# A change to a kernel

A Trainium2 kernel in Tile. Each change is traced through the code before it is run; then its result is given, and at the end why.

## The inputs

From the reference program:

~~~python
D_MODEL = 1024
BATCH = 1
SEQ = 512
DEPTH = 2
CTX_LEN = 256
GRID_W = 64
HEAD_DIM = 64
FOURIER_W = 256
FOURIER_GROUPS = 4
ATTN_HEADS = 6
ATTN_KV_HEADS = 2
ATTN_GROUP = ATTN_HEADS // ATTN_KV_HEADS
ATTN_W = ATTN_HEADS * HEAD_DIM
KV_W = ATTN_KV_HEADS * HEAD_DIM
RWKV_HEADS = 6
RWKV_W = RWKV_HEADS * HEAD_DIM
MIX_W = FOURIER_W + ATTN_W + RWKV_W
WINDOW = 128
BLOCK = 128
ROPE_BASE = 10000.0
DECAY_LORA = 64
ICLR_LORA = 64
GATE_LORA = 128
CONV_W = 3
FFN_DIM = 2752
N_MOD = 9
NORM_EPS = 1e-6
GN_EPS = 64e-5
IN_WIDTHS = (FOURIER_W, ATTN_W, KV_W, KV_W, RWKV_W, RWKV_W, RWKV_W, DECAY_LORA, DECAY_LORA, ICLR_LORA, ICLR_LORA, GATE_LORA)
IN_W = FOURIER_W + ATTN_W + 2 * KV_W + 3 * RWKV_W + 2 * DECAY_LORA + 2 * ICLR_LORA + GATE_LORA
kernel_name = 'hybrid_fourier_swa_rwkv7_prefix_dit'
_drawn_inputs = setup_inputs
def setup_inputs(seed: int = 0) -> dict:
    key = jax.random.key(seed)
    ks = jax.random.split(key, 32)
    L, D, F = DEPTH, D_MODEL, FFN_DIM
    f32 = jnp.float32
    def nrm(i, shape, scale):
        return jax.random.normal(ks[i], shape, f32) * scale
    return {
        'x': nrm(0, (BATCH, SEQ, D), 1.0),
        'c': nrm(1, (BATCH, D), 1.0),
        'ctx': nrm(2, (BATCH, CTX_LEN, D), 1.0),
        'c_ctx': nrm(3, (D,), 1.0),
        'mod_w': nrm(4, (L, D, N_MOD * D), 0.5 * D ** -0.5),
        'mod_b': nrm(5, (L, N_MOD * D), 0.02),
        'norm_g': 1.0 + nrm(6, (L, 6, D), 0.05),
        'ffn1_wi': nrm(7, (L, D, 2 * F), D ** -0.5),
        'ffn1_wo': nrm(8, (L, F, D), F ** -0.5),
        'mix_w_in': nrm(9, (L, D, IN_W), D ** -0.5),
        'mix_w_out': nrm(10, (L, MIX_W, D), MIX_W ** -0.5),
        'attn_sink': nrm(11, (L, ATTN_HEADS), 0.5),
        'rwkv_conv': nrm(12, (L, CONV_W, 3 * RWKV_W), 0.2).at[:, CONV_W // 2].add(1.0),
        'rwkv_w0': jax.random.uniform(ks[13], (L, 2, RWKV_W), f32, -6.0, 1.0),
        'rwkv_w2': nrm(14, (L, 2, DECAY_LORA, RWKV_W), 0.1),
        'rwkv_a0': nrm(15, (L, 2, RWKV_W), 0.5),
        'rwkv_a2': nrm(16, (L, 2, ICLR_LORA, RWKV_W), 0.5 * ICLR_LORA ** -0.5),
        'rwkv_g2': nrm(17, (L, GATE_LORA, RWKV_W), GATE_LORA ** -0.5),
        'rwkv_k_k': 0.85 + nrm(18, (L, RWKV_W), 0.05),
        'rwkv_k_a': 1.0 + nrm(19, (L, RWKV_W), 0.05),
        'rwkv_r_k': nrm(20, (L, RWKV_HEADS, HEAD_DIM), 0.1),
        'rwkv_ln_g': 1.0 + nrm(21, (L, RWKV_W), 0.05),
        'rwkv_ln_b': nrm(22, (L, RWKV_W), 0.02),
        'ffn2_wi': nrm(23, (L, D, 2 * F), D ** -0.5),
        'ffn2_wo': nrm(24, (L, F, D), F ** -0.5),
    }
def setup_inputs(seed=0):
    import zlib
    import numpy as np
    out = dict(_drawn_inputs(seed))
    spreads = {}
    factors = {'attn_sink': 64.0,
     'rwkv_w2': 4.426,
     'rwkv_k_k': 15.117,
     'rwkv_k_a': 3.852,
     'rwkv_ln_g': 13.609,
     'rwkv_ln_b': 33.991}
    for name, (base, spread) in spreads.items():
        noise = np.random.default_rng([zlib.crc32(name.encode()), seed]).standard_normal(out[name].shape)
        drawn = base * np.exp(spread * noise) if base else spread * noise
        out[name] = jnp.asarray(drawn.astype(out[name].dtype))
    for name, factor in factors.items():
        out[name] = (out[name] * factor).astype(out[name].dtype)
    return out
~~~

## The kernel

This version passes the check below. Parts that the changes do not touch are left out, as marked.

~~~python
from contextlib import ExitStack
import numpy as np
import concourse.bass as bass
import concourse.tile as tile
from concourse import mybir
F32 = mybir.dt.float32
F32R = mybir.dt.float32r
BF = mybir.dt.bfloat16
AF = mybir.ActivationFunctionType
OP = mybir.AluOpType
AX = mybir.AxisListType
PS = bass.MemoryType.PSUM
DR = bass.MemoryType.DRAM
D, S, CL, DEPTH, FFN = 1024, 512, 256, 2, 2752
NT = S + CL
FT = [(i, min(128, FFN - i)) for i in range(0, FFN, 128)]
LAT = [("l", i) for i in range(4)]
CTX = [("c", i) for i in range(2)]
def r32(ap):
    return ap.bitcast(F32)
class Net:
    def __init__(self, ctx, tc, a, out):
        self.ctx, self.tc, self.nc, self.a, self.out = ctx, tc, tc.nc, a, out
        nc = self.nc
        P = lambda n, **k: ctx.enter_context(self.pool(n, **k))
# ... lines 26 to 28 left out
        self.dp = P("dram", bufs=1, space=DR)
        self.dma = nc.sync.dma_start
        cp = self.cp
        self.ident = self.const("ident", [128, 128])
        self.eps = cp.tile([128, 1], F32, name="eps")
# ... lines 34 to 40 left out
    marks = None
    def mark(self, label):
        if self.marks is not None:
            self.marks.append((label, self.nc.next_id()))
    def pool(self, name, bufs=1, **k):
        if k.get("space") != DR:
            k["reuse_waits"] = "tile"
        return self.tc.tile_pool(name=name, bufs=bufs, **k)
    def const(self, name, shape, key=None):
        t = self.cp.tile(shape, F32, name=name)
        self.dma(t, self.a[key or name])
        return t
    def layer_params(self, l):
        nc, a = self.nc, self.a
        st = self.xp.tile([128, 128], F32, name="prow", tag="prow", bufs=2)
# ... lines 56 to 62 left out
        ps = self.pst.tile([128, 512], F32, name="pm", tag="m")
        nc.tensor.transpose(ps[:, :128], st, self.ident)
        pc = self.cp.tile([128, 96], F32, name=f"pcol", bufs=2)
        nc.vector.tensor_copy(pc, ps[:, :96])
        return pc
    def cond(self):
        nc = self.nc
        rows = self.xp.tile([16, 128], F32, name="crow", tag="prow", bufs=2)
        self.dma(rows[0:8], self.a["c"][0].rearrange("(k p) -> k p", p=128))
        self.dma(rows[8:16], self.a["c_ctx"].rearrange("(k p) -> k p", p=128))
        sl = self.xp.tile([16, 128], F32, name="crow2", tag="prow", bufs=2)
        nc.scalar.activation(sl, rows, AF.Silu)
        ps = self.pst.tile([128, 512], F32, name="pm", tag="m")
        nc.tensor.transpose(ps[:, :16], sl, self.ident[:16, :16])
        cT = self.cp.tile([128, 16], F32, name="cT")
        nc.vector.tensor_copy(cT, ps[:, :16])
        self.cT = cT
        self.cTz = self.cp.tile([128, 8, 32], F32, name="cTz")
# ... lines 81 to 84 left out
    def mod_tiles(self, l):
        if l not in self.md:
            self.md[l] = [self.dp.tile([2, D], F32, name=f"md{l}_{m}") for m in range(9)]
            self.mcol[l] = self.cp.tile([128, 2, 9, 8], F32, name="mcol", bufs=2)
    def mod_steps(self, l, m, wp, pf):
        nc = self.nc
        self.mod_tiles(l)
        steps = []
        for h in range(2):
            cs = slice(m * D + h * 512, m * D + (h + 1) * 512)
            st = {}
            def part(q, cs=cs, st=st):
                self.mark('mod')
                w = wp.tile([128, 4, 512], F32, name="wmod", bufs=2)
                self.dma(w, self.a["mod_w"][l, q * 512:(q + 1) * 512, cs].rearrange("(k p) c -> p k c", p=128))
                if q == 0:
                    st["ps"] = pf([128, 512])
                for g in range(4):
                    r = slice(32 * g, 32 * g + 32)
                    nc.tensor.matmul(st["ps"][r], lhsT=self.cTz[:, 4 * q + g], rhs=w[:, g], start=(q == 0), stop=(q == 1),
                                     tile_position=(0, 32 * g))
            def total(h=h, cs=cs, st=st):
                self.mark('modt')
                acc = wp.tile([128, 512], F32, name="macc", bufs=1)
                nc.scalar.copy(acc, st["ps"])
                self.dma(acc[2:3], self.a["mod_b"][l:l + 1, cs])
                ps = pf([128, 512])
                if m in (2, 5, 8):
                    nc.tensor.matmul(ps[0:2], lhsT=self.sel4, rhs=acc, start=True, stop=True)
                    row = wp.tile([2, 512], F32, name="mrow", bufs=1)
                    nc.scalar.copy(row, ps[0:2])
                    self.dma(self.md[l][m][:, h * 512:(h + 1) * 512], row)
                else:
                    for s in range(4):
                        nc.tensor.matmul(ps[:, 2 * s:2 * s + 2], lhsT=acc[:, s * 128:(s + 1) * 128], rhs=self.sel4, start=True, stop=True)
                    nc.scalar.copy(self.mcol[l][:, :, m, 4 * h:4 * h + 4], ps[:, :8].rearrange("p (s t) -> p t s", t=2))
            steps += [lambda part=part: part(0), lambda part=part: part(1), total]
        return steps
    def mod(self, l, ms, stg):
        nc = self.nc
        self.mod_tiles(l)
        ps = self.pst.tile([128, 512], F32, name="pmod", tag="m")
        nch = 2 * len(ms)
        br = self.xp.tile([128, 512], F32, name="brow", tag="xn")
# ... lines 129 to 132 left out
        for kt in range(8):
            ts = []
            for m in ms:
                t = stg.tile([128, D], F32, name="stg", tag="stg")
# ... lines 137 to 142 left out
        mr = self.xp.tile([128, 512], F32, name="mrow", tag="mrow", bufs=1)
# ... lines 144 to 149 left out
        pt = self.pst.tile([128, 4, 128], F32, name="pmT", tag="m")
# ... lines 151 to 156 left out
    def norm_cols(self, l, n, m_shift, m_scale):
        nc = self.nc
        pc, mc = self.pcol[l], self.mcol[l]
        A = self.sp.tile([128, 2, 8], F32, name="acol", tag="acol", bufs=2)
        g = pc[:, n * 8:(n + 1) * 8]
        for s in range(2):
            nc.vector.scalar_tensor_tensor(A[:, s], mc[:, s, m_scale], 1.0, g, op0=OP.add, op1=OP.mult)
        return {"l": (A[:, 0], mc[:, 0, m_shift]), "c": (A[:, 1], mc[:, 1, m_shift])}
    def gate_row(self, l, n, m, s, half):
        nc = self.nc
        t = self.xp.tile([128, D], F32, name="grow" + s, tag="grow" + s, bufs=1)
        src = self.md[l][m][(0 if s == "l" else 1), :]
        self.dma(t, bass.AP(tensor=src.tensor, offset=src.offset, ap=[[0, 128], [1, D]]))
        gb = self.xp.tile([128, D], F32, name="xn", tag="xn")
        src = self.a["norm_g"][l, n]
        self.dma(gb, bass.AP(tensor=src.tensor, offset=src.offset, ap=[[0, 128], [1, D]]))
        nc.vector.scalar_tensor_tensor(t, t, half, gb, op0=OP.mult, op1=OP.mult)
        return t
    def rstd(self, x):
        nc = self.nc
        junk = self.xp.tile([128, D], BF, name="junk", tag="junk", bufs=1)
        ss = self.sp.tile([128, 1], F32, name="ss")
        nc.scalar.activation(junk, x, AF.Square, accum_out=ss)
        sd = self.sp.tile([128, 1], F32, name="sd")
        nc.scalar.activation(sd, ss, AF.Sqrt, bias=self.eps, scale=1.0 / D)
        rs = self.sp.tile([128, 1], F32, name="rs")
        nc.vector.reciprocal(rs, sd)
        return rs
    def new_h(self):
        self.hT = {}
        for s, n in (("l", S), ("c", CL)):
            for p in ("h", "o"):
                self.hT[s, p] = self.hp.tile([128, 8, n], F32R, name=f"h{s}{p}", tag=f"h{s}{p}")
        self.xn = {}
    def prenorm(self, t, x, cols):
# ... lines 192 to 194 left out
        xn = self.xp.tile([128, D], F32, name="xn", tag="xn")
# ... lines 196 to 199 left out
        A, B = cols[s]
        pair = [self.xn[s, i - 1], xn]
        n0 = (i - 1) * 128
        for k2 in range(4):
            ps = self.pst.tile([128, 2, 256], F32, name="ptr", tag="b")
# ... lines 205 to 208 left out
            for k in range(2):
                kt = 2 * k2 + k
                f = self.xp.tile([128, 256], F32, name="hf", tag="hf", bufs=2)
# ... lines 212 to 215 left out
    def load_x(self, t):
        x = self.xp.tile([128, D], F32, name="xt", tag="xt")
        self.dma(x, self.xsrc[t])
        return x
    def start_norm(self, toks, cols):
        self.new_h()
        for t in toks:
            self.prenorm(t, self.load_x(t), cols)
    def residual(self, t, o, grow, name):
        nc = self.nc
        rs = self.rstd(o)
        x = self.load_x(t)
        nc.vector.scalar_tensor_tensor(o, o, rs, grow, op0=OP.mult, op1=OP.mult)
        nc.vector.tensor_add(x, x, o)
        return x
    def keep_x(self, t, x, name):
        d = self.dp.tile([128, D], F32, name=f"{name}_{t[0]}{t[1]}")
        self.dma(d, x)
        self.xsrc[t] = d
    def split_w(self, src, shape, w=None):
        nc = self.nc
        p = shape[0]
        t = self.rp.tile([128] + shape[1:], F32, name="stg", tag="stg", bufs=self.ring[0])
        self.dma(t[:p], src)
        h = self.rp.tile([128] + shape[1:], F32R, name="wh", tag="wh", bufs=self.ring[1])
        o = self.rp.tile([128] + shape[1:], F32R, name="wo", tag="wo", bufs=self.ring[1])
        nc.scalar.copy(h[:p], t[:p])
        nc.vector.tensor_sub(o[:p], t[:p], r32(h[:p]))
        return h, o
    def ffn(self, l, wi, wo, toks, post, mods=()):
# ... lines 246 to 249 left out
        wo = wo[l]
        mods = list(mods)
        with self.pool("ffn", bufs=1) as fp, self.pool("ring", side="right") as rp:
            self.rp, self.ring = rp, (3, 6)
            acc = {t: fp.tile([128, D], F32, name=f"acc{t[0]}{t[1]}") for t in toks}
            hT = self.hT
            chunks = [FT[i:i + 4] for i in range(0, len(FT), 4)]
            for ci, ch in enumerate(chunks):
                g = []
                for c0, w in ch:
                    gw = self.split_w(wi[:, :, c0:c0 + w], [128, 8, w])
                    uw = self.split_w(wi[:, :, FFN + c0:FFN + c0 + w], [128, 8, w])
                    pg = self.pst.tile([128, 512], F32, name="pg", tag="a")
                    pu = self.pst.tile([128, 512], F32, name="pu", tag="a")
                    def prod(ps, ww, s):
                        n = 0
                        for kt in range(8):
                            for wp, hp in ((0, "h"), (0, "o"), (1, "h")):
                                nc.tensor.matmul(ps[:w], lhsT=ww[wp][:, kt, :w], rhs=hT[s, hp][:, kt, :],
                                                 start=(n == 0), stop=(n == 23))
                                n += 1
                    prod(pg, gw, "l")
                    prod(pu, uw, "l")
                    sg = fp.tile([128, NT], F32, name="sg", bufs=2)
# ... lines 274 to 276 left out
                    if ctxs:
                        n = NT
                        pc = self.pst.tile([128, 2, CL], F32, name="pc", tag="c")
# ... lines 280 to 283 left out
                    gh = fp.tile([128, NT], F32R, name="gh", bufs=4)
                    go = fp.tile([128, NT], F32R, name="go", bufs=4)
# ... lines 286 to 291 left out
                for t in toks:
                    t0 = t[1] * 128 + (S if t[0] == "c" else 0)
                    for hf in range(2):
                        cs = slice(hf * 512, hf * 512 + 512)
                        ps = self.pst.tile([128, 512], F32, name="po", tag="b")
# ... lines 297 to 308 left out
    def mixer(self, l, need_ctx):
        nc, tc, a = self.nc, self.tc, self.a
        self.l = l
        self.need_ctx = need_ctx
        win = a["mix_w_in"][l].rearrange("(k p) c -> p k c", p=128)
        hT = self.hT
        with self.pool("mixo", bufs=1) as mo:
            self.mo = mo
            self.sink = mo.tile([128, 2, 6], F32, name="sink")
# ... lines 318 to 320 left out
            w2t = [mo.tile([102, 384], F32, name=f"w2t{z}") for z in range(2)]
# ... lines 322 to 326 left out
            a2t = mo.tile([128, 384], F32, name="a2t")
            self.dma(a2t, a["rwkv_a2"][l].rearrange("z r c -> (z r) c"))
            g2t = mo.tile([128, 384], F32, name="g2t")
            self.dma(g2t, a["rwkv_g2"][l])
            oka = mo.tile([128, 3], F32, name="oka")
            pc = self.pcol[l]
            nc.vector.tensor_scalar(oka, pc[:, 84:87], -0.5, 1.0, op0=OP.mult, op1=OP.add)
            sel = mo.tile([128, 3, 6], F32, name="sel")
            self.dma(sel, a["sel"])
            tw = [mo.tile([(102, 65)[z], NT], F32, name=f"tw{z}") for z in range(2)]
            for z in range(2):
                nc.gpsimd.memset(tw[z][64:65], 1.0)
            za = mo.tile([128, NT], F32, name="za")
            self.zgd = self.dp.tile([128, NT], F32, name=f"zgd{l}")
            self.mixd = [self.dp.tile([128, NT], F32, name=f"mixd{l}_{i}") for i in range(8)]
            self.rw = dict(w2t=w2t, a2t=a2t, g2t=g2t, oka=oka, tw=tw, za=za, sel=sel)
            bones = mo.tile([128, 128], F32, name="bones")
            self.dma(bones, a["bones"])
            self.rkd = self.dp.tile([128, 6, NT], F32, name=f"rkd{l}")
            self.bvd = self.dp.tile([128, 3, NT], F32, name=f"bvd{l}")
            self.vtd = self.dp.tile([2, 64, 12, 3, 64], F32, name=f"vtd{l}")
            self.qd = self.dp.tile([128, 3, NT], F32, name=f"qd{l}")
            wm = mo.tile([128, 2, 128], F32, name="wm")
            self.dma(wm, a["wmask"])
            kf = mo.tile([128, NT], F32, name="kf")
            vt = mo.tile([128, 6, 128], F32, name="vt")
            self.att = (wm, kf, vt)
            with self.pool("ring", side="right") as rp, self.pool("psi", bufs=1, space=PS) as pi:
                self.rp, self.ring = rp, (3, 3)
                self.at = lambda shape, name="at": pi.tile(shape, F32, name=name, tag="at", bufs=5)
                def proj(c0, ctxs=True, lat=True):
                    pieces = c0 if isinstance(c0, list) else [(c0, 128)]
                    t = rp.tile([128, 8, 128], F32, name="stg", tag="stg", bufs=3)
# ... lines 360 to 363 left out
                    h = rp.tile([128, 8, 128], F32R, name="wh", tag="wh", bufs=3)
                    lo = rp.tile([128, 8, 128], F32R, name="wo", tag="wo", bufs=3)
# ... lines 366 to 368 left out
                    for s, n in (("l", S), ("c", CL)):
# ... lines 370 to 372 left out
                        ps = pi.tile([128, 512], F32, name="pi" + s, tag="pi" + s, bufs=2 if s == "l" else 1)
# ... lines 374 to 383 left out
                for z in range(2):
                    t = rp.tile([102, 384], F32, name="selT", bufs=1)
                    self.dma(t[96:102], a["selT"])
                    nc.gpsimd.tensor_mul(w2t[z][96:102], w2t[z][96:102], t[96:102])
                def unit_keys():
                    parts = ((0, 512), (512, 256))
                    ss = [self.at([128, 512]) for _ in parts]
                    for p in range(3):
                        sq = rp.tile([128, NT], F32, name="sqk", tag="t3", bufs=2)
# ... lines 393 to 400 left out
                def conv(i, cv, ctxs):
                    pl, pcx = proj(896 + 128 * i, ctxs=ctxs)
                    w = [pc[:, 48 + 9 * j + i:49 + 9 * j + i] for j in range(3)]
                    for ps, c in ((pl, cv[:, :S]), (pcx, cv[:, S:])):
                        if ps is None:
                            continue
                        nc.scalar.mul(c, ps, w[1])
                        nc.vector.scalar_tensor_tensor(c[:, 1:], ps[:, :-1], w[0], c[:, 1:], op0=OP.mult, op1=OP.add)
                        nc.vector.scalar_tensor_tensor(c[:, :-1], ps[:, 1:], w[2], c[:, :-1], op0=OP.mult, op1=OP.add)
                    return cv
                n = NT if need_ctx else S
                ck = []
                for p in range(3):
                    ck.append(conv(3 + p, rp.tile([128, NT], F32, name=f"ck{p}", bufs=1), True))
# ... lines 415 to 424 left out
                zg = rp.tile([128, NT], F32, name="zg", tag="t3", bufs=2)
# ... lines 426 to 432 left out
                for p in range(3):
                    r = conv(p, rp.tile([128, NT], F32, name="r", bufs=1), need_ctx)
                    self.dma(self.rkd[:, p, :n], r[:, :n])
                    v = conv(6 + p, rp.tile([128, NT], F32, name="v", bufs=1), True)
                    vk = rp.tile([128, 6, 2, 64], F32, name="vk", tag="t3", bufs=2)
# ... lines 438 to 453 left out
    def qkv(self, l, proj, need_ctx):
        self.mark('qkv')
        nc, at, rp = self.nc, self.at, self.rp
        wm, kf, vt = self.att
        cos = rp.tile([128, S], F32, name="cos", bufs=1)
        sin = rp.tile([128, S], F32, name="sin", bufs=1)
        perm = rp.tile([128, 128], F32, name="perm", bufs=1)
# ... lines 461 to 463 left out
        def rope(ps, dst):
            raw = rp.tile([128, S], F32, name="raw", bufs=2)
            nc.scalar.copy(raw, ps)
            p2 = at([128, S])
            nc.tensor.matmul(p2, lhsT=perm, rhs=raw, start=True, stop=True)
            nc.vector.tensor_mul(dst, raw, cos)
            nc.vector.tensor_mul(raw, p2, sin)
            nc.gpsimd.tensor_add(dst, dst, raw)
# ... lines 472 to 474 left out
        vf = rp.tile([128, NT], F32, name="vf", tag="t3", bufs=2)
# ... lines 476 to 478 left out
        for t0, n in ((0, 4), (4, 2)):
# ... lines 480 to 483 left out
        for i in range(3):
            pl, pcx = proj([(256 + 64 * i, 64), (256 + 64 * (3 + i), 64)], ctxs=need_ctx)
            q = rp.tile([128, NT], F32, name="q", tag="t3", bufs=2)
# ... lines 487 to 491 left out
    def attention(self, need_ctx, at):
# ... lines 493 to 495 left out
        def scores(b, i, kv):
# ... lines 497 to 503 left out
            if kv == 0:
                q = ap.tile([128, 128], F32, name="q", bufs=2)
# ... lines 506 to 508 left out
            den = ap.tile([128, 4], F32, name="den", bufs=2)
            mx = ap.tile([128, 3], F32, name="mx", bufs=2)
# ... lines 511 to 527 left out
            p = ap.tile([128, 640], F32, name="pr", bufs=2)
# ... lines 529 to 539 left out
        def outputs(b, i, kv):
# ... lines 541 to 543 left out
            pb = ap.tile([128, 640], F32, name="ptb", bufs=1)
            for j0 in range(0, len(kbs), 4):
                w = min(4, len(kbs) - j0)
                pt = at([128, 4, 128])
                for j in range(w):
                    nc.tensor.transpose(pt[:, j], p[:, (j0 + j) * 128:(j0 + j + 1) * 128], self.ident)
                (nc.scalar.copy if j0 else nc.vector.tensor_copy)(
                    pb[:, j0 * 128:(j0 + w) * 128], pt.rearrange("q a b -> q (a b)")[:, :w * 128])
            o = at([128, 128])
            for j, kb in enumerate(kbs):
                nc.tensor.matmul(o[r], lhsT=vt[:, kb, r], rhs=pb[:, j * 128:(j + 1) * 128],
                                 start=(j == 0), stop=(j == len(kbs) - 1))
            ob = ap.tile([128, 128], F32, name="ob", bufs=2)
            nc.scalar.copy(ob[r], o[r])
            self.dma(self.mixd[2 + i][r, b * 128:b * 128 + 128], ob[r])
        units = [(b, i, kv) for b in ((4, 5, 0, 1, 2, 3) if need_ctx else range(4)) for i in range(3) for kv in range(2)]
        for j, u in enumerate(units + [None]):
            if u:
                steps.append(lambda u=u: scores(*u))
            if j:
                steps.append(lambda u=units[j - 1]: outputs(*u))
        return steps
    def fourier(self, l, proj, need_ctx):
        self.mark('fou')
        nc, tc, at = self.nc, self.tc, self.at
        nt = 6 if need_ctx else 4
        with self.pool("fou", side="right") as fp:
            ch = fp.tile([128, 256], F32, name="chan")
            self.dma(ch, self.a["dftc"])
            tl = fp.tile([128, 2, 4, S], F32, name="dftl")
            self.dma(tl, self.a["dftl"])
            if need_ctx:
                tcx = fp.tile([128, 2, 2, CL], F32, name="dftx")
                self.dma(tcx, self.a["dftx"])
            for g in range(2):
                f = fp.tile([128, NT], F32, name="f", bufs=2)
# ... lines 580 to 583 left out
                zz = fp.tile([128, nt, 256], F32, name="zz")
# ... lines 585 to 589 left out
                for s, t0, n, tab in (("l", 0, 4, tl), ("c", 4, 2, None)):
# ... lines 591 to 597 left out
                    for t in range(n):
                        for cs in range(2):
                            nc.tensor.matmul(p[:, :w], lhsT=zz[:, t0 + t, cs * 128:(cs + 1) * 128], rhs=tab[:, cs, t],
                                             start=(k == 0), stop=(k == 2 * n - 1))
                            k += 1
                    o = fp.tile([128, 512], F32, name="fo", bufs=1)
                    nc.vector.tensor_copy(o[:, :w], p[:, :w])
                    self.dma(self.mixd[g][:, t0 * 128:t0 * 128 + w], o[:, :w])
    def rwkv(self, l, need_ctx):
        self.mark('rw')
        nc, tc, a = self.nc, self.tc, self.a
        R = self.rw
        tw, za, w2t, pc = R["tw"], R["za"], R["w2t"], self.pcol[l]
        kappa = float(np.exp(np.float64(-0.5)))
        with self.pool("rw", bufs=1) as rp, self.pool("psr", bufs=1, space=PS) as pp:
            pa = lambda shape: pp.tile(shape, F32, name="pa", tag="pa", bufs=2)
            pb = lambda shape: pp.tile(shape, F32, name="pb", tag="pb", bufs=2)
            pz = lambda shape: pp.tile(shape, F32, name="pz", tag="pz", bufs=1)
            at = lambda shape: pp.tile(shape, F32, name="at", tag="at", bufs=2)
            pf = lambda shape: pp.tile(shape, F32, name="pf", tag="pf", bufs=1)
            cst = {}
            for n, shape in (("tri", [128, 2, 128]), ("mkb", [128, 2, 64]), ("mka", [128, 2, 64]), ("mko", [128, 2, 64]),
                             ("cen", [128, 128])):
                cst[n] = rp.tile(shape, F32, name=n)
                self.dma(cst[n], a[n])
            sel = R["sel"]
            gneps = rp.tile([128, 1], F32, name="gneps")
            nc.vector.memset(gneps, 64e-5)
            hka = rp.tile([128, 3], F32, name="hka")
            nc.vector.tensor_scalar(hka, pc[:, 84:87], 0.5, None, op0=OP.mult)
            ha0 = rp.tile([128, 6], F32, name="ha0")
# ... lines 629 to 633 left out
            DX = [rp.tile([128, 12, 64], F32, name=f"DX{i}") for i in range(2)]
            for t in DX:
                nc.gpsimd.memset(t, 0.0)
            KIs = [rp.tile([128, 4, 128], F32, name=f"KI{i}") for i in range(2)]
# ... lines 638 to 641 left out
            def newZ(gi):
                if gi not in Z:
                    Z[gi] = rp.tile([128, 4, 3, 2, 64], F32, name="Z", bufs=2)
                return Z[gi]
            def stage_a(gi, z, t0, want_y):
                self.mark(f"A{gi}")
                W = 128 if want_y else 64
                MG = rp.tile([128, 3, 4, 2, 128], F32, name="MG", bufs=2)
                HB = self.hp.tile([128, 4096], F32, name="HB", tag=("hlh", "hlo")[gi % 2])
                BL, AA = (HB[:, i:i + 1536].rearrange("q (p c n) -> q p c n", p=3, c=4) for i in (0, 1536))
                LAB = HB[:, 3072:3840].rearrange("q (u n) -> q u n", n=64)
# ... lines 653 to 656 left out
                kr = rp.tile([128, 6, 256], F32, name="kr", bufs=2)
                self.dma(kr[:, i0:], self.rkd[:, i0:, t0:t0 + 256])
                sg = []
                for t in range(2):
                    ps = pa([128, 384])
                    mm(ps, tw[z][:65, t0 + t * 128:t0 + (t + 1) * 128], w2t[z][:65])
                    q = rp.tile([128, 384], F32, name="sg", bufs=2)
# ... lines 664 to 666 left out
                for p in range(3):
# ... lines 668 to 672 left out
                    ep = rp.tile([128, 4, 65], F32, name="ep", bufs=2)
                    em = rp.tile([128, 256], F32, name="em", bufs=2)
# ... lines 675 to 680 left out
                    kn = rp.tile([128, 256], F32, name="kn", bufs=2)
                    nc.vector.tensor_mul(kn, k, pn)
                    av = rp.tile([128, 256], F32, name="av", bufs=2)
# ... lines 684 to 689 left out
                    At = rp.tile([128, 4, 64], F32, name="At", bufs=2)
                    nc.vector.tensor_mul(At, c4(kn), ep[:, :, exc])
                    kd = rp.tile([128, 256], F32, name="kd", bufs=2)
# ... lines 693 to 695 left out
                    KI = KIs[p % 2]
                    Kt = KI[:, :, :64]
                    Bt = rp.tile([128, 4, 64], F32, name="Bt", bufs=2)
# ... lines 699 to 731 left out
            def stage_v(gi, t0):
                zt = newZ(gi)
                for h, rr in halves:
                    self.dma(zt[halves[1 - h][1], :, :, h, :], self.vtd[h, :, t0 // 64:t0 // 64 + 4])
            def stage_b(gi, z):
                self.mark(f"B{gi}")
                G = sets[gi]
                LAB = G["LAB"]
                HC = self.hp.tile([128, 2048], F32, name="HC", tag=("hch", "hco")[gi % 2])
                NM, Q = (HC[:, i:i + 768].rearrange("q (u n) -> q u n", n=64) for i in (0, 768))
                LB, XB = (HC[:96, i:i + 256].rearrange("q (t s) -> q t s", t=16) for i in (1536, 1792))
                nc.gpsimd.tensor_mul(NM, LAB, cst["mko"][:, z][:, None, :].to_broadcast([128, 12, 64]))
                blocks = [(hb, slice(hb * 16, hb * 16 + 16), slice(hb % 4 * 16, hb % 4 * 16 + 16)) for hb in range(8)]
                d0 = self.dp.tile([8, 12, 16, 16], F32, name=f"d0_{l}_{gi}")
                for hb, r, c in blocks:
                    self.dma(d0[hb].rearrange("u t s -> t u s"), LAB[r, :, c])
                self.dma(LB.rearrange("g t s -> g (t s)"), d0.rearrange("g u t s -> (g u) (t s)"))
                self.dma(XB.rearrange("p a b -> p (a b)"), a["eye16"])
                tmp = G["tmp"]
                e = nc.vector
                for k in range(15):
                    n, w = 15 - k, k + 1
                    if z == 0:
                        ro, co, i = slice(k + 1, 16), slice(0, w), k
                    else:
                        ro, co, i = slice(0, n), slice(n, 16), n
                    tv = tmp[:, :n * w].rearrange("p (a b) -> p a b", b=w)
                    e.tensor_mul(tv, LB[:, i, ro][:, :, None].to_broadcast([96, n, w]),
                                 XB[:, i, co][:, None, :].to_broadcast([96, n, w]))
                    e.tensor_add(XB[:, ro, co], XB[:, ro, co], tv)
                d1 = self.dp.tile([8, 12, 16, 16], F32, name=f"d1_{l}_{gi}")
                self.dma(d1.rearrange("g u a b -> (g u) (a b)"), XB.rearrange("p a b -> p (a b)"))
                X = DX[gi % 2]
                for hb, r, c in blocks:
                    self.dma(X[r, :, c], d1[hb].rearrange("u a b -> a u b"))
                G.update(NM=NM, Q=Q, D=X)
            def stage_c(gi, z, want_y):
                self.mark(f"C{gi}")
                G = sets[gi]
                MG, D, AA, BL, NM, Q = (G[n] for n in ("MG", "D", "AA", "BL", "NM", "Q"))
                W = 128 if want_y else 64
# ... lines 773 to 778 left out
                def prod(w, r, p):
                    ps = pb([128, 4, 128])
                    for c in range(4):
                        for h, rr in halves:
                            mm(ps[rr, c, :W], w[rr, 4 * p + c], r[rr, c, :W])
                    return ps[:, :, :W]
                U = {}
# ... lines 786 to 788 left out
                for it in range(3):
                    for p in range(3):
                        ps = prod(Q, U[p], p)
                        U[p] = rp.tile([128, 4, 128], F32, name="U", bufs=3)
# ... lines 793 to 800 left out
            def chain(gi, z, t0, want_y, more):
# ... lines 802 to 810 left out
                for si, c in enumerate(order):
# ... lines 812 to 817 left out
                    if si == 3:
                        carry[z] = rp.tile([128, 3, 64], F32, name=f"S{z}", bufs=1)
# ... lines 820 to 824 left out
                if want_y:
                    first = t0 not in ys
                    if first:
                        ys[t0] = rp.tile([128, 3, 256], F32, name="y", bufs=2)
# ... lines 829 to 839 left out
            def readout(gi, t0):
                self.mark('read')
                ts = slice(t0, t0 + 256)
                y = ys[t0]
                sq, bn = (sets[gi]["HB"][:, i:i + 768].rearrange("q (p n) -> q p n", p=3) for i in (0, 768))
                zg = rp.tile([128, 256], F32, name="zg", bufs=1)
                self.dma(zg, self.zgd[:, ts])
                self.dma(bn, self.bvd[:, :, ts])
                for p0, n in ((0, 2), (2, 1)):
                    ps = pz([128, 2, 256])
                    for p in range(n):
                        mm(ps[:, p], cst["cen"], y[:, p0 + p])
                    nc.scalar.activation(sq[:, p0:p0 + n], ps[:, :n], AF.Square)
                    nc.vector.tensor_copy(y[:, p0:p0 + n], ps[:, :n])
                ps = pz([128, 256])
                for p in range(3):
                    mm(ps[96:102], sel[:, p], sq[:, p], p == 0, p == 2)
                rs = rp.tile([102, 256], F32, name="rs", bufs=1)[96:102]
                nc.scalar.activation(rs, ps[96:102], AF.Sqrt, bias=gneps[96:102], scale=1.0 / 64)
                nc.vector.reciprocal(rs, rs)
                for p in range(3):
                    ps = pz([128, 2, 256])
                    mm(ps[:, 0], w2t[1][96:102, p * 128:(p + 1) * 128], rs)
                    mm(ps[:, 1], R["g2t"][:, p * 128:(p + 1) * 128], zg)
                    nc.vector.tensor_mul(sq[:, p], y[:, p], ps[:, 0])
                    nc.vector.scalar_tensor_tensor(sq[:, p], sq[:, p], pc[:, 90 + p:91 + p], bn[:, p], op0=OP.add, op1=OP.add)
                    nc.vector.tensor_mul(sq[:, p], sq[:, p], ps[:, 1])
                    self.dma(self.mixd[5 + p][:, ts], sq[:, p])
            groups = [(0, S, need_ctx, True), (1, S, need_ctx, True), (0, 0, True, True), (1, 256, True, True),
                      (0, 256, True, False), (1, 0, True, False)]
            def pre(gi):
                z, t0, wy, _ = groups[gi]
                stage_a(gi, z, t0, wy)
                stage_v(gi, t0)
                stage_b(gi, z)
            units = self.attention(need_ctx, at)
            done = {1: S, 4: 256, 5: 0}
            nu = len(units)
            extra = []
            for ll, ms in ((l, (5, 6, 7, 8)), (l + 1, range(5))):
                for m in ms:
                    if ll < DEPTH:
                        extra += self.mod_steps(ll, m, rp, pf)
            ne = len(extra)
            def fill(upto):
                while units and nu - len(units) < upto * nu:
                    units.pop(0)()
                    while extra and ne - len(extra) < ne * (nu - len(units)) / nu:
                        extra.pop(0)()
            fill(0.1)
            pre(0)
            fill(0.25)
            pre(1)
            for gi, (z, t0, wy, more) in enumerate(groups):
                fill((gi + 2) / 7)
                stage_c(gi, z, wy)
                chain(gi, z, t0, wy, more)
                if gi in done and (need_ctx or gi != 1):
                    readout(gi, done[gi])
                if gi + 2 < 6:
                    pre(gi + 2)
    def out_proj(self, l, need_ctx, post):
        self.mark('out')
        nc, tc = self.nc, self.tc
        n = NT if need_ctx else S
        wo = self.a["mix_w_out"][l]
        with self.pool("ring", side="right") as rp:
            gs, ws = [], []
            for k in range(8):
                t = rp.tile([128, D], F32, name="stg", tag="stg", bufs=2)
                if 2 <= k < 5:
                    i = k - 2
                    self.dma(t[0:64], wo[256 + 64 * i:320 + 64 * i])
                    self.dma(t[64:128], wo[448 + 64 * i:512 + 64 * i])
                else:
                    self.dma(t, wo[k * 128:(k + 1) * 128])
                wh = rp.tile([128, D], F32R, name=f"wh{k}")
                wl = rp.tile([128, D], F32R, name=f"wl{k}")
                nc.scalar.copy(wh, t)
                nc.vector.tensor_sub(wl, t, r32(wh))
                ws.append((wh, wl))
            for k in range(8):
                m = rp.tile([128, NT], F32, name="stg", tag="stg", bufs=2)
                self.dma(m[:, :n], self.mixd[k][:, :n])
                mh = rp.tile([128, NT], F32R, name=f"mh{k}")
                ml = rp.tile([128, NT], F32R, name=f"ml{k}")
                nc.scalar.copy(mh[:, :n], m[:, :n])
                nc.vector.tensor_sub(ml[:, :n], m[:, :n], r32(mh[:, :n]))
                gs.append((mh, ml))
            for t in LAT + (CTX if need_ctx else []):
                t0 = t[1] * 128 + (S if t[0] == "c" else 0)
                o = rp.tile([128, D], F32, name="o", bufs=1)
                for hf in range(2):
                    cs = slice(hf * 512, hf * 512 + 512)
                    ps = self.pst.tile([128, 512], F32, name="po", tag="a")
                    k = 0
                    for (mh, ml), (wh, wl) in zip(gs, ws):
                        for g, w in ((mh, wh), (ml, wh), (mh, wl)):
                            nc.tensor.matmul(ps, lhsT=g[:, t0:t0 + 128], rhs=w[:, cs], start=(k == 0), stop=(k == 23))
                            k += 1
                    nc.scalar.copy(o[:, cs], ps)
                post(t, o)
    def main(self):
        st = ExitStack()
        self.xp = st.enter_context(self.pool("x", bufs=2))
        ps = st.enter_context(self.pool("ps", bufs=1, space=PS))
        bufs = {"a": 4, "b": 2, "c": 1, "m": 1}
        class PT:
            def tile(self, shape, dt, name, tag):
                return ps.tile(shape, dt, name=name, tag=tag, bufs=bufs[tag])
        self.pst = PT()
        return st
    def stager(self, rp):
        net = self
        class R:
            def tile(self, shape, dt, name, tag):
                return rp.tile(shape, dt, name=name, tag=tag, bufs=net.ring[0])
        return R()
    def run(self, stop=None):
# ... lines 959 to 961 left out
        def grows(l, n, m, streams, half):
            for s in streams:
                self.grow[s] = self.gate_row(l, n, m, s, half)
        def mods(l, *ms):
            return lambda rp: self.mod(l, ms, self.stager(rp))
        def after(nxt, first):
            st = {}
            def post(t, o):
                x = self.residual(t, o, self.grow[t[0]], first)
                if stop == first:
                    d = self.out[0, t[1] * 128:(t[1] + 1) * 128, :]
                    if t[0] == "l":
                        self.dma(d, x)
                    return
                if nxt is None:
                    self.dma(self.out[0, t[1] * 128:(t[1] + 1) * 128, :], x)
                    return
                if not st:
                    self.new_h()
                    st["c"] = self.norm_cols(*nxt)
                if not (t[0] == "c" and first == f"x1_{DEPTH - 1}"):
                    self.keep_x(t, x, first)
                self.prenorm(t, x, st["c"])
            return post
        with self.main():
            self.cond()
            self.pcol[0] = self.layer_params(0)
            with self.pool("ms", bufs=4) as mp:
                self.mod(0, (0, 1), mp)
            self.start_norm(LAT + CTX, self.norm_cols(0, 0, 0, 1))
            hooks = [mods(0, 2, 3), mods(0, 4),
                     lambda rp: grows(0, 1, 2, "lc", 0.5)]
            self.ffn(0, a["ffn1_wi"], a["ffn1_wo"], LAT + CTX, after((0, 2, 3, 4), "x1_0"), hooks)
        if stop == "x1_0":
            return
        for l in range(DEPTH):
            lastl = l == DEPTH - 1
            toks = LAT if lastl else LAT + CTX
            ss = "l" if lastl else "lc"
            self.mixer(l, not lastl)
            with self.main():
                grows(l, 3, 5, ss, 1.0)
                self.out_proj(l, not lastl, after((l, 4, 6, 7), f"x2_{l}"))
                if stop == f"x2_{l}":
                    return
# ... lines 1007 to 1010 left out
                    def h0(rp):
                        self.pcol[l + 1] = self.layer_params(l + 1)
# ... lines 1013 to 1020 left out
def consts():
# ... lines 1022 to 1026 left out
    col = np.tile(np.arange(64), S // 64).astype(f)
# ... lines 1028 to 1035 left out
    def dft(n):
        t = 2 * np.pi * (np.outer(np.arange(n), np.arange(n)) % n) / n
        return np.cos(t), np.sin(t)
    cc, cs = dft(64)
# ... lines 1040 to 1059 left out
    c["eye16"] = np.tile(np.eye(16, dtype=f).reshape(1, 256), (96, 1))
    return {n: np.ascontiguousarray(v, dtype=f) for n, v in c.items()}
_INS = ['x', 'c', 'ctx', 'c_ctx', 'mod_w', 'mod_b', 'norm_g', 'ffn1_wi', 'ffn1_wo', 'mix_w_in', 'mix_w_out',
        'attn_sink', 'rwkv_conv', 'rwkv_w0', 'rwkv_w2', 'rwkv_a0', 'rwkv_a2', 'rwkv_g2', 'rwkv_k_k', 'rwkv_k_a',
        'rwkv_r_k', 'rwkv_ln_g', 'rwkv_ln_b', 'ffn2_wi', 'ffn2_wo']
def build(inputs, stop=None):
# ... lines 1066 to 1070 left out
    for name, v in data.items():
        arrays[f"in_{name}_dram"] = v
        args[name] = nc.dram_tensor(f"in_{name}_dram", v.shape, mybir.dt.from_np(v.dtype), kind="ExternalInput").ap()
    out = nc.dram_tensor("out_0_dram", (1, S, D), F32, kind="ExternalOutput").ap()
# ... lines 1075 to 1077 left out
def kernel(**inputs):
    from concourse.bass_utils import run_bass_kernel_spmd as _run
    nc, arrays = build(inputs)
    r = _run(nc, [arrays], core_ids=[0])
    return r.results[0]["out_0_dram"]
~~~

## The check

Each version is built for the chip and then run in the instruction-level simulator with its race detector on. The run must end, and the outputs must be finite and agree with the reference within bounds. A version can fail by a data race, a semaphore race, a deadlock, NaN or inf, wrong values, a read of memory that it has not written, or a refusal by the build. The simulator fills memory that was never written with NaN and refuses most reads of bytes that still belong to an earlier tile. Tile gives a tile its slot at its first write; tiles of one tag take their slots in the order in which the code first writes them, while other ready work may be reordered; a deadlock over slots is found when the kernel is built.

## Change 1, to the kernel above

~~~diff
--- before.py
+++ after.py
@@ -338,7 +338,8 @@
                 nc.gpsimd.memset(tw[z][64:65], 1.0)
             za = mo.tile([128, NT], F32, name="za")
             self.zgd = self.dp.tile([128, NT], F32, name=f"zgd{l}")
-            self.mixd = [self.dp.tile([128, NT], F32, name=f"mixd{l}_{i}") for i in range(8)]
+            self.mixd = self.dp.tile([128, 8, NT], F32, name=f"mixd{l}")
+            self.part = [self.dp.tile([128, D], F32, name=f"part{l}_{i}") for i in range(6)]
             self.rw = dict(w2t=w2t, a2t=a2t, g2t=g2t, oka=oka, tw=tw, za=za, sel=sel)
             bones = mo.tile([128, 128], F32, name="bones")
             self.dma(bones, a["bones"])
@@ -555,7 +556,7 @@
                                  start=(j == 0), stop=(j == len(kbs) - 1))
             ob = ap.tile([128, 128], F32, name="ob", bufs=2)
             nc.scalar.copy(ob[r], o[r])
-            self.dma(self.mixd[2 + i][r, b * 128:b * 128 + 128], ob[r])
+            self.dma(self.mixd[r, 2 + i, b * 128:b * 128 + 128], ob[r])
         units = [(b, i, kv) for b in ((4, 5, 0, 1, 2, 3) if need_ctx else range(4)) for i in range(3) for kv in range(2)]
         for j, u in enumerate(units + [None]):
             if u:
@@ -602,7 +603,7 @@
                             k += 1
                     o = fp.tile([128, 512], F32, name="fo", bufs=1)
                     nc.vector.tensor_copy(o[:, :w], p[:, :w])
-                    self.dma(self.mixd[g][:, t0 * 128:t0 * 128 + w], o[:, :w])
+                    self.dma(self.mixd[:, g, t0 * 128:t0 * 128 + w], o[:, :w])
     def rwkv(self, l, need_ctx):
         self.mark('rw')
         nc, tc, a = self.nc, self.tc, self.a
@@ -864,7 +865,11 @@
                     nc.vector.tensor_mul(sq[:, p], y[:, p], ps[:, 0])
                     nc.vector.scalar_tensor_tensor(sq[:, p], sq[:, p], pc[:, 90 + p:91 + p], bn[:, p], op0=OP.add, op1=OP.add)
                     nc.vector.tensor_mul(sq[:, p], sq[:, p], ps[:, 1])
-                    self.dma(self.mixd[5 + p][:, ts], sq[:, p])
+                    if t0 == 0:
+                        nc.scalar.copy(self.tail[0][:, p], sq[:, p])
+                        nc.vector.tensor_sub(self.tail[1][:, p], sq[:, p], r32(self.tail[0][:, p]))
+                if t0:
+                    self.dma(self.mixd[:, 5:, ts], sq)
             groups = [(0, S, need_ctx, True), (1, S, need_ctx, True), (0, 0, True, True), (1, 256, True, True),
                       (0, 256, True, False), (1, 0, True, False)]
             def pre(gi):
@@ -874,18 +879,33 @@
                 stage_b(gi, z)
             units = self.attention(need_ctx, at)
             done = {1: S, 4: 256, 5: 0}
-            nu = len(units)
-            extra = []
+            order = [4, 5, 0, 1, 2, 3] if need_ctx else [0, 1, 2, 3]
+            stack = ExitStack()
+            mods, outs = [], [(qt, t) for qt in range(4) for t in order]
+            mp = stack.enter_context(self.pool("mods", side="right"))
             for ll, ms in ((l, (5, 6, 7, 8)), (l + 1, range(5))):
                 for m in ms:
                     if ll < DEPTH:
-                        extra += self.mod_steps(ll, m, rp, pf)
-            ne = len(extra)
-            def fill(upto):
-                while units and nu - len(units) < upto * nu:
+                        mods += self.mod_steps(ll, m, mp, pf)
+            nu, ne, no = len(units), len(mods), len(outs)
+            fl = {}
+            def fill(x):
+                n = int(min(1, x / 0.75) * nu)
+                while len(mods) > ne * (1 - x / 0.5) and mods:
+                    if nu - len(units) < n * (ne - len(mods)) / ne:
+                        units.pop(0)()
+                    else:
+                        mods.pop(0)()
+                while nu - len(units) < n:
                     units.pop(0)()
-                    while extra and ne - len(extra) < ne * (nu - len(units)) / nu:
-                        extra.pop(0)()
+                if not mods and "op" not in fl:
+                    stack.close()
+                    fl["op"] = stack.enter_context(self.pool("outp", side="right"))
+                while outs and not mods and no - len(outs) < no * (x - 0.5) / 0.5:
+                    qt, t = outs.pop(0)
+                    while nu - len(units) <= 12 * order.index(t) + 12 and units:
+                        units.pop(0)()
+                    self.out_part(qt, t, fl, pf)
             fill(0.1)
             pre(0)
             fill(0.25)
@@ -898,46 +918,67 @@
                     readout(gi, done[gi])
                 if gi + 2 < 6:
                     pre(gi + 2)
+            stack.close()
+    def wout(self, rp, stg, l, k, cs, name):
+        nc, wo = self.nc, self.a["mix_w_out"][l]
+        n = cs.stop - cs.start
+        t = rp.tile([128, n], F32, name=stg, bufs=2)
+        if 2 <= k < 5:
+            i = k - 2
+            self.dma(t[0:64], wo[256 + 64 * i:320 + 64 * i, cs])
+            self.dma(t[64:128], wo[448 + 64 * i:512 + 64 * i, cs])
+        else:
+            self.dma(t, wo[k * 128:(k + 1) * 128, cs])
+        w = [rp.tile([128, n], F32R, name=f"{name}{j}") for j in range(2)]
+        nc.scalar.copy(w[0], t)
+        nc.vector.tensor_sub(w[1], t, r32(w[0]))
+        return w
+    def split_mix(self, rp, src, n, bufs):
+        nc = self.nc
+        x = rp.tile([128, n, 128], F32, name="om", bufs=bufs)
+        self.dma(x, src)
+        m = [rp.tile([128, n, 128], F32R, name=f"om{j}", bufs=bufs) for j in range(2)]
+        nc.scalar.copy(m[0], x)
+        nc.gpsimd.tensor_sub(m[1], x, r32(m[0]))
+        return m
+    def out_part(self, qt, t, fl, pf):
+        self.mark('outp')
+        nc, rp, l = self.nc, fl["op"], self.l
+        cs = slice(qt * 256, qt * 256 + 256)
+        if qt not in fl:
+            fl[qt] = [self.wout(rp, "ostg", l, k, cs, f"ow{k}") for k in range(5)]
+        m = self.split_mix(rp, self.mixd[:, :5, t * 128:t * 128 + 128], 5, 1)
+        ps = pf([128, 256])
+        n = 0
+        for k in range(5):
+            for g, w in ((0, 0), (1, 0), (0, 1)):
+                nc.tensor.matmul(ps, lhsT=m[g][:, k], rhs=fl[qt][k][w], start=(n == 0), stop=(n == 14))
+                n += 1
+        o = rp.tile([128, 256], F32, name="oo", bufs=1)
+        nc.scalar.copy(o, ps)
+        self.dma(self.part[t][:, cs], o)
     def out_proj(self, l, need_ctx, post):
         self.mark('out')
         nc, tc = self.nc, self.tc
-        n = NT if need_ctx else S
-        wo = self.a["mix_w_out"][l]
         with self.pool("ring", side="right") as rp:
-            gs, ws = [], []
-            for k in range(8):
-                t = rp.tile([128, D], F32, name="stg", tag="stg", bufs=2)
-                if 2 <= k < 5:
-                    i = k - 2
-                    self.dma(t[0:64], wo[256 + 64 * i:320 + 64 * i])
-                    self.dma(t[64:128], wo[448 + 64 * i:512 + 64 * i])
+            ws = [self.wout(rp, "stg", l, k, slice(0, D), f"w{k}") for k in range(5, 8)]
+            for t in (CTX if need_ctx else []) + [LAT[i] for i in (2, 3, 0, 1)]:
+                t0 = t[1] * 128 + (S if t[0] == "c" else 0)
+                if t0 < 256:
+                    m = [x[:, :, t0:t0 + 128] for x in self.tail]
                 else:
-                    self.dma(t, wo[k * 128:(k + 1) * 128])
-                wh = rp.tile([128, D], F32R, name=f"wh{k}")
-                wl = rp.tile([128, D], F32R, name=f"wl{k}")
-                nc.scalar.copy(wh, t)
-                nc.vector.tensor_sub(wl, t, r32(wh))
-                ws.append((wh, wl))
-            for k in range(8):
-                m = rp.tile([128, NT], F32, name="stg", tag="stg", bufs=2)
-                self.dma(m[:, :n], self.mixd[k][:, :n])
-                mh = rp.tile([128, NT], F32R, name=f"mh{k}")
-                ml = rp.tile([128, NT], F32R, name=f"ml{k}")
-                nc.scalar.copy(mh[:, :n], m[:, :n])
-                nc.vector.tensor_sub(ml[:, :n], m[:, :n], r32(mh[:, :n]))
-                gs.append((mh, ml))
-            for t in LAT + (CTX if need_ctx else []):
-                t0 = t[1] * 128 + (S if t[0] == "c" else 0)
-                o = rp.tile([128, D], F32, name="o", bufs=1)
+                    m = self.split_mix(rp, self.mixd[:, 5:, t0:t0 + 128], 3, 2)
+                o = rp.tile([128, D], F32, name="o", bufs=2)
+                self.dma(o, self.part[t0 // 128])
                 for hf in range(2):
                     cs = slice(hf * 512, hf * 512 + 512)
                     ps = self.pst.tile([128, 512], F32, name="po", tag="a")
-                    k = 0
-                    for (mh, ml), (wh, wl) in zip(gs, ws):
-                        for g, w in ((mh, wh), (ml, wh), (mh, wl)):
-                            nc.tensor.matmul(ps, lhsT=g[:, t0:t0 + 128], rhs=w[:, cs], start=(k == 0), stop=(k == 23))
-                            k += 1
-                    nc.scalar.copy(o[:, cs], ps)
+                    n = 0
+                    for k in range(3):
+                        for g, w in ((0, 0), (1, 0), (0, 1)):
+                            nc.tensor.matmul(ps, lhsT=m[g][:, k], rhs=ws[k][w][:, cs], start=(n == 0), stop=(n == 8))
+                            n += 1
+                    nc.vector.tensor_add(o[:, cs], o[:, cs], ps)
                 post(t, o)
     def main(self):
         st = ExitStack()
@@ -998,10 +1039,14 @@
             lastl = l == DEPTH - 1
             toks = LAT if lastl else LAT + CTX
             ss = "l" if lastl else "lc"
+            tail = ExitStack()
+            tp = tail.enter_context(self.pool("tail", side="right"))
+            self.tail = [tp.tile([128, 3, 256], F32R, name=f"tail{j}") for j in range(2)]
             self.mixer(l, not lastl)
             with self.main():
                 grows(l, 3, 5, ss, 1.0)
                 self.out_proj(l, not lastl, after((l, 4, 6, 7), f"x2_{l}"))
+                tail.close()
                 if stop == f"x2_{l}":
                     return
                 if lastl:
~~~

### Trace

1. The diff, hunk by hunk.
 - `mixer`: `mixd` becomes one DRAM tile [128, 8, NT]. `part`, six DRAM tiles [128, D], is new.
 - `outputs`: destination `self.mixd[r, 2 + i, ...]`.
 - `fourier`: destination `self.mixd[:, g, ...]`.
 - `readout`: for `t0 == 0` the result goes into `self.tail[0..1]` (SBUF, F32R). Otherwise one DMA of `sq` goes to `mixd[:, 5:, ts]`.
 - `rwkv`: pool "mods", then pool "outp", both on the right side. New `fill`, lists `mods` and `outs`, and PSUM tag `pf` is used by `out_part`.
 - New `wout`, `split_mix`, `out_part`. `out_proj` handles k = 5..7 only, adds `part`, and takes tokens in a new order.
 - `run`: pool "tail" on the right around `mixer` and `out_proj`.

2. `mixd` indices. The old tile `mixd[i]` is now `mixd[:, i]`. Attention writes `[r, 2 + i, b*128 : b*128+128]`, a two-dimensional slice matching `ob[r]`. Fourier writes planes 0 and 1 at `t0 * 128`, which is 0 or 512. The readout writes [128, 3, 256] from `sq`, which is `HB[:, 0:768]` viewed as (p=3, n=256). Shapes agree.

3. Does `out_part` read attention blocks before they are issued? Steps are s0, then s1, o0, s2, o1, and so on, ending with o34, o35. The printed loop puts o_k at index 2(k+1), the last at 71 of 72. Position j in `order` ends with unit 6j+5, at index 12j+12 (for j = 5 the last step, 71). The guard `while nu - len(units) <= 12 * order.index(t) + 12 and units` stops only at 12j+13 steps or an empty list. For t=4, j=0: 13 steps, through o5 at index 12. For t=0, j=2: 37 steps, through o17 at index 36. For t=3, j=5: all 72. Without context, `order` is 0..3 and `nu` is 48, and the last block empties the list. The initial `steps` is in an unprinted line; the count assumes it starts empty. The write precedes the read in code, so Tile records it on the DRAM tile.

4. `fill` by hand, layer 0: `nu` 72, `ne` 9·6 = 54, `no` 24.
 - x=0.1: n = 9, mods popped until 43 remain (bound 43.2).
 - x=3/7: bound 54·0.143 = 7.7, so 7 remain; the pool stays open.
 - x=4/7: the bound is negative and `and mods` ends it at empty. Then `stack.close()` and "outp" opens. n = 54; outs while done < 3.43, so 4 go.
 - x=1: `(1 - 0.5) / 0.5` is 1, so all 24 go.

 Inside the first loop `units.pop(0)` needs done < n·fraction ≤ nu, so the list is not empty. Layer 1: `ne` = 4·6 = 24 (l+1 is not below DEPTH), `nu` 48, `no` 16; no division by zero. All parts are written before `out_proj`.

5. Can `mods` leave a `pf` tile open across an `out_part`? At x=3/7 seven steps remain, so a triple is cut after its second part and `st["ps"]` stays live. The next users of `pf` are the remaining steps, because `while outs and not mods` keeps `out_part` back. Tag `pf` with one buffer is then taken in turn: each `out_part` copies `ps` to `oo` before the next allocation. No cycle.

6. Slots in "outp". `ow{k}{j}` has one buffer and is rewritten at each new `qt`. `outs` is ordered by `qt` first, so every matmul on the old weights is written before the new `wout`. `ostg` has two buffers, and each is freed by its copy and subtraction. `om`, `om0`, `om1` have one each, read within the same call. Names ow00..ow41 are distinct. The waits all point backward in the program, so no slot cycle.

7. Pools on the right side. "tail" opens first; ring and fou open and close within `mixer`; then mods, closed before outp; `stack.close()` stands inside the `rw` block. In `out_proj` ring closes before `tail.close()`. The order is last in, first out. The pool of `attention` is in unprinted lines; "mods" is entered after `self.attention` is called and leaves before the `rw` block ends.

8. Space. Moving wmod (16 KiB), macc (2 KiB) and mrow (2 KiB) out of `rw` into "mods" leaves 20 KiB. "outp" needs ostg 2 + ow 10 + om 7.5 + oo 1 = 20.5 KiB, after mods is closed. Tail adds 2·3·256·4 = 6 KiB for the whole mixer, including the ring phase. The base total cannot be formed from the printed lines; this stays an open but small growth. `out_proj` shrinks: ring is now 8 + 24 + 9 + 8 = 49 KiB against 8 + 64 + 48 + 4 = 124.

9. Is `tail` written before read, and only where needed? Groups 1, 4, 5 read out t0 = 512, 256, 0. Group 5 fills `tail[0][:, p]` and `tail[1][:, p]` for p = 0..2 over all 256 columns. `out_proj` uses tail only for `t0 < 256`, slicing 0:128 and 128:256. Tokens l2, l3 read `mixd[:, 5:, 256:512]` from group 4, and context tokens read 512:768 from group 1, which reads out when `need_ctx`. Covered in both layers.

10. Operands. `lhsT=m[g][:, k]` is [128, 128] F32R; `rhs` is [128, 256] or [128, 512] F32R, within one bank. Groups run 15 matmuls (`n == 14`) and 9 (`n == 8`), each with one start. `tensor_add(o, o, ps)` has one PSUM input, which the Trainium skill's PSUM page allows VectorE. `nc.gpsimd.tensor_sub(m[1], x, r32(m[0]))` touches SBUF only. Its F32R output on that engine is something the Trainium skill does not say; as a two-input elementwise operation on SBUF it has no PSUM operand to refuse.

11. Arithmetic. Old sum: k = 0..7 with three products each. New: k = 0..4 into `part` in four 256-column quarters, then k = 5..7 plus `part`. `wout` retains the row mapping for k = 2..4. `part[t0 // 128]` gives 4 and 5 for context, equal to the `t` in `order`. Only the association of an fp32 sum changes.

12. New token order c0, c1, l2, l3, l0, l1. `prenorm` pairs `self.xn[s, i - 1]` with the current tile, `n0 = (i - 1) * 128`. Even indices still directly precede odd ones, so two `xn` slots suffice. Some of `prenorm` is left out. `new_h` runs at the first post, and the hT tags hch and hco are separate from hlo, which group 5's HB occupies; the later write waits for its release.

13. Names: `order` in `rwkv` could meet the `order` in `chain`, but no outer one existed before, so `chain` binds its own. `self.l` is set at the start of `mixer`.

14. Weighing. No race, stale read or cycle was found. What remains is the 6 KiB growth during the mixer, whose base is unseen, and the F32R output on GpSimd. The riskiest access is `out_part`'s read of `mixd[:, :5]`, closed by the guard `<= 12 * order.index(t) + 12`. The forecast is a pass.

Verdict before the run: it passes the check (chance of passing: 77 in 100).

### Result

The version passed the check.

## Why change 1 passed

A near version produced NaN or inf:

~~~text
NonfiniteError: mixd0_4636 has 24576 nan elements, 30%
~~~

From that version to this one:

~~~diff
--- before.py
+++ after.py
@@ -904,5 +904,5 @@
                 while outs and not mods and no - len(outs) < no * (x - 0.5) / 0.5:
                     qt, t = outs.pop(0)
-                    while nu - len(units) <= 6 * order.index(t) + 6 and units:
+                    while nu - len(units) <= 12 * order.index(t) + 12 and units:
                         units.pop(0)()
                     self.out_part(qt, t, fl, pf)
~~~

The weakest place is `out_part`'s load of `self.mixd[:, :5, t * 128:t * 128 + 128]`: Tile orders it only behind writes already issued in code, and attention writes are still queued in `units`. Each of the 36 units gives a `scores` and an `outputs` step. Block position j therefore ends with its last `outputs` at index 12j + 12, so 12j + 13 steps must have been popped; the last block ends instead with the last step of the list, index 71 in layer 0, so the list must be empty. The loop `while nu - len(units) <= 12 * order.index(t) + 12 and units:` forces exactly that.

The near version counted `6 * order.index(t) + 6`. At x = 5/7 in layer 0, n is 68 and 11 parts may be out, so part (0, 3), the sixth, is issued. It needs all 72 steps, while the near guard asks for only 37. Indices 68, 70 and 71, the `outputs` of units 33, 34 and 35, were still queued. Each writes 64 × 128 values, together 24576. The load is 128 × 5 × 128 = 81920 values, and 24576 of those is 30%: both of the message's numbers. The earlier four parts, at x = 4/7, were safe because n = 54 exceeds the 49 needed.

The rule comes from the check, which fills unwritten memory with NaN, and from the code's issue order.

The trace in hindsight. Step 3 decided it: it placed each block's last `outputs` at 12j + 12 (71 for the last block in layer 0) and showed that the guard stops only after 12j + 13 steps or on an empty list. Steps 4, 5 and 8 recount correctly, including 54, 24 and 3.43, the seven steps left, and 20 and 20.5 KiB. Step 3 assumed `steps` starts empty in a left-out line; the near version's 24576 fits that count. Step 7 on `attention`'s pool, step 8 on the base space total and step 12 on `prenorm` leaned on left-out lines. The pass settles, for the build and the simulator, the space doubt and the F32R output of `nc.gpsimd.tensor_sub`; neither was run on a chip.

To carry over. When a consumer is interleaved with a queue of deferred producer steps, count the queue in its own steps (here two per unit, with `outputs` one unit behind). Check that the guard pops the last needed write before the read is issued, on the trip where the general schedule is not already ahead.
